# A change to a kernel

A Trainium2 kernel in raw Bass. Each change is traced through the code before it is run; then its result is given, and at the end why.

## The inputs

From the reference program:

~~~python
D_MODEL = 1024
BATCH = 1
SEQ = 256
DEPTH = 2
HEAD_DIM = 64
N_HEADS = 4
MIX_WIDTH = N_HEADS * HEAD_DIM
N_BRANCH = 4
NORM_EPS = 1e-6
MASK_VALUE = -1e30
SB_QBLOCK = 128
RWKV_DECAY_LORA = 64
RWKV_AAA_LORA = 64
RWKV_MV_LORA = 32
RWKV_GATE_LORA = 128
RWKV_GN_EPS = 64e-5
MOBA_BLOCK = 256
MOBA_TOPK = 3
MOBA_QCHUNK = 32
ROPE_THETA = 500000.0
ROPE_DIM = HEAD_DIM // 4
HGRN_CHUNK = 16
D_FF = -(-(8 * D_MODEL) // (3 * 256)) * 256
SB_COLS = 3 * MIX_WIDTH
RWKV_COLS = 3 * MIX_WIDTH + RWKV_DECAY_LORA + RWKV_AAA_LORA + RWKV_GATE_LORA
MOBA_COLS = 3 * MIX_WIDTH
HGRN_COLS = 4 * MIX_WIDTH
SB_OFF = 0
RWKV_OFF = SB_OFF + SB_COLS
MOBA_OFF = RWKV_OFF + RWKV_COLS
HGRN_OFF = MOBA_OFF + MOBA_COLS
GATE_OFF = HGRN_OFF + HGRN_COLS
IN_COLS = GATE_OFF + N_BRANCH * D_MODEL
DEPTH_2 = 1
GRID_W = 64
CTX_LEN = 256
MLA_HEADS = 8
QK_NOPE = 128
QK_ROPE = 64
V_DIM = 128
Q_LORA = 384
KV_LORA = 256
ROPE_BASE = 10000.0
ROPE_PAIRS = QK_ROPE // 4
Q_BLOCK = 128
ML_HEADS = 4
def setup_inputs(seed=0):
    out = dict(first_inputs(seed))
    for name, value in second_inputs(seed + 1).items():
        if name != "x":
            out[name + "_2"] = value
    return out
def setup_inputs(seed=0):
    import zlib
    import numpy as np
    out = dict(_drawn_inputs(seed))
    spreads = {}
    factors = {'rwkv_k_k': 5.491,
     'rwkv_gn_w': 5.96,
     'rwkv_gn_b': 6.034,
     'rwkv_v0': 5.82,
     'hgrn_gn_g': 6.109,
     'final_g': 2.674,
     'ctx_2': 3.308,
     'b_mod_2': 3.99,
     'norm1_2': 8.0,
     'q_norm_2': 8.0,
     'w_uq_2': 3.894,
     'kv_norm_2': 8.0,
     'conv_b_2': 8.0,
     'ml_norm_2': 8.0,
     'ml_skip_2': 8.0,
     'norm2_2': 8.0,
     'final_norm_2': 2.803}
    for name, (base, spread) in spreads.items():
        noise = np.random.default_rng([zlib.crc32(name.encode()), seed]).standard_normal(out[name].shape)
        drawn = base * np.exp(spread * noise) if base else spread * noise
        out[name] = jnp.asarray(drawn.astype(out[name].dtype))
    for name, factor in factors.items():
        out[name] = (out[name] * factor).astype(out[name].dtype)
    return out
~~~

## The kernel

This version passes the check below. Parts that the changes do not touch are left out, as marked.

~~~python
from contextlib import ExitStack
import numpy as np
import concourse.bass as bass
from concourse import mybir
ALU = mybir.AluOpType
ACT = mybir.ActivationFunctionType
F32 = mybir.dt.float32
I32 = mybir.dt.int32
U32 = mybir.dt.uint32
AX = mybir.AxisListType.X
L = 2
DFF = 2816
# ... lines 13 to 17 left out
IN1 = 7680
# ... lines 19 to 22 left out
EARLY, LATE = 1856, 528
def constants():
# ... lines 25 to 27 left out
    parts = {}
# ... lines 29 to 60 left out
    ch = np.arange(128) % 64
# ... lines 62 to 74 left out
    row = np.repeat(np.arange(4, dtype=np.float32), 64)
# ... lines 76 to 128 left out
class Line:
# ... lines 130 to 136 left out
    def mark(self, *names):
        for name in names:
            assert not self.final or self.table[name] == (self.sem, self.n), name
            self.table[name] = (self.sem, self.n)
    def wait_ge(self, *names):
        for name in names:
            if name is None or (not self.final and name not in self.table):
                continue
            self.wait_at(*self.table[name])
# ... lines 146 to 155 left out
    def ts(self, out, x, s1, op0, s2=None, op1=None):
        self.own()
        if s2 is None:
            return self.e.tensor_scalar(out, x, s1, None, op0)
        return self.e.tensor_scalar(out, x, s1, s2, op0, op1)
# ... lines 161 to 163 left out
    def cp(self, out, x):
        self.own()
        return self.e.tensor_copy(out, x)
    def recip(self, out, x):
        self.own()
        return self.e.reciprocal(out, x)
# ... lines 170 to 175 left out
    def act(self, out, x, f, scale=1.0, bias=None, accum=None):
        self.own()
        kw = {}
        if bias is not None:
            kw["bias"] = bias
        if accum is not None:
            kw["accum_out"] = accum
        return self.e.activation(out, x, f, scale=scale, **kw)
# ... lines 184 to 188 left out
    def group3(self, out, parts, first=True, end=True):
# ... lines 190 to 192 left out
    def then_inc(self, sem, n):
        return self
class Counter:
    def wait_ge(self, sem, value):
        return Counted()
# ... lines 198 to 201 left out
    transpose = activation = tensor_tensor = tensor_scalar = scalar_tensor_tensor = tensor_copy = one
    tensor_reduce = reciprocal = memset = dma_start = max = max_index = match_replace = preload_act_table = one
# ... lines 204 to 212 stand in the diff
                continue
            for _ in range(plan[min(n, len(plan) - 1)] if mixers else 1):
# ... lines 215 to 220 stand in the diff
    with ExitStack() as ctx:
        sem = lambda n: ctx.enter_context(nc.semaphore(n))
# ... lines 223 to 226 left out
        cst0 = ctx.enter_context(nc.sbuf_tensor("cst0", list(a["cst0"].shape), F32))
# ... lines 228 to 248 left out
        def alloc(*shape):
            n = int(np.prod(shape))
            o = place["top"]
            if o < LOW < o + n:
                o = LOW
            place["top"] = o + n
            assert place["top"] <= ARENA, (place["top"], ARENA)
            return shaped(low[:, o:o + n] if o < LOW else high[:, o - LOW:o - LOW + n], shape)
# ... lines 257 to 270 left out
        def pc(key, i=0, n=1):
            return col[:, ooff[key] + i:ooff[key] + i + n]
# ... lines 273 to 276 left out
        mod = alloc(48, 2)
        cc = alloc(8, 2)
        late = alloc(LATE)
# ... lines 280 to 289 left out
        lb = alloc(L, 2)
        oml = alloc(L, 2)
        noml = alloc(L, 2)
        oka = alloc(L, 2)
        dl = alloc(2)
        ha0 = alloc(L, 2)
# ... lines 296 to 300 left out
        B = Space()
        B.mg = alloc(8, 256)
        B.xg = B.mg
        B.gates = alloc(8, 256)
        ys = [alloc(2, 256) for _ in range(3)]
        ys = [ys[0], ys[0], ys[1], ys[2]]
        B.rs = alloc(256)
        B.h = alloc(8, 256)
        B.tm = alloc(2, 256)
        B.sqk = alloc(4, 256)
        B.sv = alloc(2, 256)
        B.mqk = alloc(4, 256)
        B.mv = alloc(2, 256)
        B.hq = alloc(2, 256)
        B.hf = alloc(2, 256)
        B.hi = alloc(2, 256)
        B.hg = alloc(2, 256)
        mark = place["top"]
        R = Space()
        R.rp = alloc(8, 257)
        R.p = alloc(8, 256)
        R.r, R.k, R.v = R.p[:, 0:2, :], R.p[:, 2:4, :], R.p[:, 4:6, :]
# ... lines 323 to 330 stand in the diff
        R.vg = halves(mm_[:, 256:768])
        R.dv = halves(mm_[:, 768:1280])
        R.kk = alloc(2, 256)
        R.t1 = alloc(2, 256)
        R.t2 = alloc(2, 256)
        R.bo = alloc(2, 256)
        R.ec = alloc(2, 256)
        R.ene = alloc(4, 256)
        R.en, R.ee = R.ene[:, 0:2, :], R.ene[:, 2:4, :]
        R.AR = alloc(2, 2, 2, 128)
        R.KB = alloc(2, 2, 256)
        R.em = alloc(2, 2)
        R.Vt = alloc(2, 256)
        R.KBt = alloc(2, 256)
        R.Lm = alloc(8, 128)
        R.Lq = R.Lm.rearrange("p (j q) n -> p j q n", q=2)
        R.D = flat(R.rp)[:, 0:1024].rearrange("p (a n) -> p a n", a=8)
        R.DT = flat(R.rp)[:, 1024:2048].rearrange("p (a n) -> p a n", a=8)
        R.X = flat(R.ene).rearrange("p (a n) -> p a n", a=8)
        R.S = alloc(2, 2, 64)
        R.Wt = alloc(256)
        R.U = alloc(256)
        R.y = alloc(2, 256)
        R.st = alloc(2, 8)
        free_to(mark)
        gx = [B.gates] + [alloc(8, 256) for _ in range(2)]
        H = Space()
        H.key = alloc(2, 256)
        H.lf = alloc(2, 256)
        H.lfT = alloc(2, 256)
        H.E = alloc(2, 2, 256)
        H.ST = alloc(8, 128)
        H.STt = alloc(4, 128)
        H.y = alloc(2, 256)
        H.tmp = alloc(2, 256)
        H.st = alloc(2, 8)
# ... lines 367 to 378 left out
        F.buf = [ralloc(2, 2048) for _ in range(3)]
# ... lines 380 to 400 left out
        T.buf = [ralloc(2, 2048) for _ in range(3)]
# ... lines 402 to 410 left out
        T.kn = alloc(8, 512)
# ... lines 412 to 424 left out
        T.g3 = alloc(512)
# ... lines 426 to 477 left out
        ps = lambda name: banks[bank_of.get(name, 0)][:, :]
        wslot = lambda name: slots[slot_of.get(name, 0)]
        IN1 = [("hq", 2560, 512, "cccc"), ("hg", 3072, 512, "01cc"), ("sq", 0, 512, "cccc"), ("sv", 512, 256, "01"),
               ("mq", 1792, 512, "cccc"), ("mv", 2304, 256, "01")]
        gate_col = lambda n, ch: 3584 + 1024 * n + 512 * ch
# ... lines 483 to 489 stand in the diff
        v2 = lambda b: b[:, :].rearrange("p (a n) -> p a n", a=2)
# ... lines 491 to 502 left out
        for nm, c0, w, N in IN2:
            for s0 in range(0, w, 512):
                parts = [(o, min(256, w - o)) for o in range(s0, min(w, s0 + 512), 256)]
# ... lines 506 to 519 left out
        def sync_program(S):
            turn = {"n": 0}
# ... lines 522 to 534 left out
            def columns(name, view, c0, w):
                k = view.shape[0] // 128
                load(name, (lambda t: t[:, 0:k * w].rearrange("p (k n) -> p k n", k=k),
                            view[:, c0:c0 + w].rearrange("(k p) n -> p k n", p=128)))
            def units(l, c0, w, n):
                columns(f"{l}w{c0}", a["w_in"][l], c0, w)
                for _ in range(n):
                    yield
                    yield
# ... lines 544 to 552 stand in the diff
                        load(f"mod{g3}{kq}", (lambda t: t.rearrange("p (k n) -> p k n", k=2),
# ... lines 554 to 559 stand in the diff
            def none(n):
                for _ in range(n):
                    yield
            S.e.dma_start(cst0[:, :], a["cst0"]).then_inc(s_first, 16)
            for l in range(L):
                for ch in (1, 0):
                    columns(f"{l}w{768 + 512 * ch}", a["w_in"][l], 768 + 512 * ch, 512)
                if l == 0:
# ... lines 568 to 577 stand in the diff
                    columns(f"{l}o{half}", a["w_out"][l], 512 * half, 512)
                for j in FJOBS:
                    if j[0] == "f" and j[2] == 0:
                        load(fname(l, j), *[(lambda t, z=z: t.rearrange("p (z k n) -> p z k n", z=2, k=8)[:, z],
                                             a[nm][l][:, 256 * j[1]:256 * j[1] + 256]
                                             .rearrange("(k p) n -> p k n", p=128))
                                            for z, nm in enumerate(("w_ffn_gate", "w_ffn_up"))])
# ... lines 585 to 622 left out
        def tensor_program(PE):
            turn = {"m": 0, "p": 0, "f": 0}
# ... lines 625 to 627 left out
            def take_bank(i, made, release):
                PE.wait_ge(freed.get(i))
                bank_of[made] = i
                freed[i] = release
                return banks[i]
            def take(kind, made, release):
                which = pool[kind]
                turn[kind] += 1
                return take_bank(which[(turn[kind] - 1) % len(which)], made, release)
            def transposes(lst):
                for o, z in lst:
                    k = z.shape[0]
                    ins = PE.e.transpose(o, z, ident[0:k, 0:k])
                return ins
# ... lines 642 to 647 left out
            def units(l, nm, c0, w, parts):
                wt = halves(wslot(f"{l}w{c0}")[:, 0:8 * w], 8)
                PE.wait_ge(f"{l}w{c0}")
                o = 0
                for i, kind in enumerate(parts):
                    b = take("p", f"{l}{nm}{i}.ps", f"{l}{nm}{i}.out")
                    if kind == "c":
                        out = b[:, 0:256]
                        prs = [(wt[:, j, o:o + 128], B.h[:, j, :]) for j in range(8)]
                        o += 128
                    else:
                        t = int(kind)
                        out = b[:, 0:256]
                        prs = [(B.h[:, j, 128 * t:128 * t + 128], wt[:, j, o:o + 256]) for j in range(8)]
                        o += 256 if t == 1 else 0
                    PE.group(out, prs[0:4], end=False)
                    yield
                    PE.group(out, prs[4:8], first=False).then_inc(*PE(f"{l}{nm}{i}.ps"))
                    yield
                PE.mark(f"{l}w{c0}.used")
# ... lines 668 to 680 stand in the diff
                        for k in range(2):
                            for j in range(4):
# ... lines 683 to 693 stand in the diff
            def rwkv(l):
                PE.wait_ge(f"{l}th", f"{l}th1")
# ... lines 696 to 704 left out
                PE.wait_ge(f"{l}sg")
# ... lines 706 to 787 left out
                for t in range(2):
# ... lines 789 to 817 left out
                    if t == 0:
                        b = take("m", f"{l}S.ps", f"{l}S")
                        for hd in range(4):
                            po, i = 64 * (hd % 2), hd // 2
                            ins = PE.group(b[po:po + 64, 64 * i:64 * i + 64],
                                           [(R.KBt[:, 0, 64 * hd:64 * hd + 64], R.U[:, 64 * hd:64 * hd + 64]),
# ... lines 824 to 829 stand in the diff
                            for t in range(2) for i in range(2)]).then_inc(*PE(f"{l}yT.ps"))
                yield
            def stick(l):
# ... lines 833 to 862 left out
            def moba(l):
# ... lines 864 to 868 left out
                for hd in range(4):
# ... lines 870 to 887 left out
                    PE.e.matmul(out[:, 128:256], vh(1), M.PT[:, hd, 256:384], start=False, stop=True).then_inc(
# ... lines 889 to 899 stand in the diff
                    po, n = 64 * (hd % 2), at_(hd, t)
                    ins = one(bs[n // 4][:, 128 * (n % 4):128 * (n % 4) + 128],
                              H.key[po:po + 64, hd // 2, 128 * t:128 * t + 128],
                              B.hq[po:po + 64, hd // 2, 128 * t:128 * t + 128])
                ins.then_inc(*PE(f"{l}hs.ps"))
                PE.wait_ge(f"{l}lfT")
# ... lines 906 to 934 left out
                for t in range(2):
                    for hd in range(4):
                        prs = [(H.ST[:, at_(hd, t), :], B.hi[:, t, 64 * hd:64 * hd + 64])]
                        if t:
                            prs.append((H.STt[:, 2 * (hd % 2) + hd // 2, :], B.hi[:, 0, 64 * hd:64 * hd + 64]))
                        ins = PE.group(b[:, 256 * t + 64 * hd:256 * t + 64 * hd + 64], prs)
                ins.then_inc(*PE(f"{l}hy.ps"))
            def hgrn_turned(l):
                PE.wait_ge(f"{l}hn")
# ... lines 944 to 953 stand in the diff
                PE.mark(f"{l}b{n}.used")
            def project(name, wname, w, z, N, widths, o, kind="p"):
                for i, m in enumerate(widths):
                    b = take(kind, f"{name}{i}.ps", f"{name}{i}")
                    PE.wait_ge(wname)
                    PE.group(b[0:m, 0:N], [(w[:, j, o:o + m], z[:, j, 0:N]) for j in range(w.shape[1])]).then_inc(
# ... lines 960 to 965 stand in the diff
                    kn = fwidth(j) // (256 if j[0] == "f" else 512)
                    bf = F.buf[m % 3]
                    wh, wl = (halves(bf[:, q, 0:fwidth(j)], kn) for q in range(2))
# ... lines 969 to 997 left out
            for l in range(L):
                pool["m"], pool["p"] = [0, 1, 2, 3, 4], [5, 6, 7]
                rw = rwkv(l)
                for n, i in enumerate(RP):
# ... lines 1002 to 1014 left out
                    if n in EARLY_STEPS[l]:
                        if l == 0:
# ... lines 1017 to 1029 stand in the diff
                    for m in range(4):
                        i = 4 * half + m
                        PE.wait_ge(f"{l}o{half}", f"{l}mg")
                        b = take("m", f"{l}xo{i}.ps", f"{l}xo{i}")
                        PE.group(b[:, 0:256], [(w[:, j, 128 * m:128 * m + 128], B.mg[:, j, :])
# ... lines 1035 to 1268 left out
            def row(name, column, hh):
# ... lines 1270 to 1273 left out
            between = {("gate", i): (lambda i=i: rest_of_tokens(i)) for i in range(8)}
# ... lines 1275 to 1324 left out
        def scalar_program(A):
            Exp, Ln, Copy, Tanh = ACT.Exp, ACT.Ln, ACT.Copy, ACT.Tanh
# ... lines 1327 to 1334 left out
            def evict(l, nm, i, out, f=Copy, scale=1.0, bias=None, name=None):
                A.wait_ge(f"{l}{nm}{i}.ps")
                A.act(out, ps(f"{l}{nm}{i}.ps")[:, 0:256], f, scale=scale, bias=bias).then_inc(
                    *A(name or f"{l}{nm}{i}.out"))
            def input_unit(l, nm, i):
# ... lines 1340 to 1355 left out
                if nm == "mv":
                    evict(l, nm, i, B.mv[:, i, :])
            def late(n, done):
                for i in range(n):
                    yield
                    if i:
                        done(i - 1)
                    yield
                done(n - 1)
# ... lines 1365 to 1373 stand in the diff
            def rwkv(l):
                A.wait_ge(f"{l}p6")
                A.act(R.th[0:64, :], R.p[0:64, 6, :], Tanh).then_inc(*A(f"{l}th"))
                A.wait_ge(f"{l}lw.ps")
                A.act(R.lw, v2(ps(f"{l}lw.ps")), Tanh, scale=0.5).then_inc(*A(f"{l}lw.out"))
                A.wait_ge(f"{l}av.ps", "ha0")
                for i in range(2):
                    A.act(R.av[:, i, :], ps(f"{l}av.ps")[:, 256 * i:256 * i + 256], Tanh, scale=0.5,
                          bias=ha0[:, l, i:i + 1]).then_inc(*A())
                A.mark(f"{l}av.out")
                A.wait_ge(f"{l}p7")
                A.act(R.sg, R.p[:, 7, :], Tanh, scale=0.5).then_inc(*A(f"{l}sg.out"))
                yield
                A.wait_ge(f"{l}g.ps")
                take_copy(R.g, v2(ps(f"{l}g.ps"))).then_inc(*A(f"{l}g"))
                yield
                if l:
                    yield
                    A.wait_ge(f"{l}vg.ps")
                    for i in range(2):
                        A.act(R.vg[:, i, :], ps(f"{l}vg.ps")[:, 256 * i:256 * i + 256], Tanh, scale=0.5,
                              bias=hv0[:, i:i + 1]).then_inc(*A())
# ... lines 1396 to 1403 stand in the diff
                A.act(R.ec, v2(ps(f"{l}wc.ps")), Exp).then_inc(*A())
                A.act(R.en, v2(ps(f"{l}wc.ps")), Exp, scale=-1.0).then_inc(*A())
                A.act(R.ee, v2(ps(f"{l}we.ps")), Exp).then_inc(*A(f"{l}ee"))
                yield
                A.wait_ge(f"{l}Vt.ps")
                take_copy(R.Vt, v2(ps(f"{l}Vt.ps"))).then_inc(*A(f"{l}Vt"))
# ... lines 1410 to 1419 stand in the diff
                    A.wait_ge(f"{l}sz{hd}.ps")
                    A.act(K.az[:, hd, :], ps(f"{l}sz{hd}.ps")[:, 0:384], ACT.Abs).then_inc(*A(f"{l}az{hd}"))
                    yield
                A.act(K.az, K.az, Exp, scale=-1.0).then_inc(*A())
                A.act(K.az, K.az, Ln, bias=misc(0)).then_inc(*A(f"{l}az"))
                yield
                yield
                for hd in range(4):
                    A.wait_ge(f"{l}sa{hd}.ps")
                    A.act(K.az[:, hd, :], ps(f"{l}sa{hd}.ps")[:, 0:384], Exp).then_inc(*A(f"{l}sa{hd}"))
                    yield
                    yield
            def moba(l):
                yield
                for hd in range(4):
                    A.wait_ge(f"{l}mm{hd}")
                    for t, (lo, hi_) in enumerate(((0, 128), (128, 384))):
                        A.act(M.P[:, hd, lo:hi_], ps(f"{l}ms{hd}.ps")[:, lo:hi_], Exp, bias=M.st[:, hd, t, 1:2],
                              accum=M.st[:, hd, t, 2:3]).then_inc(*A())
                    A.mark(f"{l}mp{hd}")
                    yield
                    A.wait_ge(f"{l}mt{hd}.ps")
                    take_copy(M.PT[:, hd, :], ps(f"{l}mt{hd}.ps")[:, 0:384]).then_inc(*A(f"{l}mt{hd}"))
# ... lines 1443 to 1451 stand in the diff
                    if lev > 1:
                        A.wait_ge(f"{l}hl{lev - 2}.ps")
                    A.act(H.E[:, lev % 2, :, :], v2(ps(f"{l}he{lev}.ps")), Exp).then_inc(*A(f"{l}he{lev}"))
                    yield
                A.wait_ge(f"{l}hvar")
                A.act(H.st[:, 1, :], H.st[:, 1, :], Ln, scale=1.0 / 64, bias=misc(1)).then_inc(*A())
                A.act(H.st[:, 1, :], H.st[:, 1, :], Exp, scale=-0.5).then_inc(*A(f"{l}hrs"))
# ... lines 1459 to 1479 left out
            def begin(l, i, name):
                A.wait_ge(name)
                A.act(B.xg[:, i, :], x[:, i, :], Copy, scale=pc(("norm1_g", l), i)).then_inc(*A(f"{l}xg{i}"))
                A.act(B.gates[:, i, :], x[:, i, :], ACT.Square, scale=1.0 / 32).then_inc(*A())
# ... lines 1484 to 1486 left out
            for l in range(L):
                if l == 0:
                    for i in range(4, 8):
                        A.act(B.xg[:, i, :], x[:, i, :], Copy, scale=pc(("norm1_g", 0), i)).then_inc(*A(f"0xg{i}"))
                    squares("0n1", B.gates, x, 1024)
# ... lines 1492 to 1508 stand in the diff
                for i in range(8):
                    A.wait_ge(f"{l}xo{i}")
                    A.act(fr(F.hh[:, i, :]), x[:, i, :], Copy, scale=pc(("norm2_g", l), i)).then_inc(*A(f"{l}n2.hi{i}"))
                    A.act(F.sq[:, i, :], x[:, i, :], ACT.Square, scale=1.0 / 32).then_inc(*A())
                A.mark(f"{l}n2.sq")
                ffn(l)
                if l + 1 < L:
# ... lines 1516 to 1683 left out
            for t in range(2):
# ... lines 1685 to 1689 left out
                A.act(E.sr[:, t, 3:4], E.sr[:, t, 2:3], ACT.Sqrt, scale=1.0 / 1024, bias=misc(1)).then_inc(*A(f"ort{t}"))
        def vector_program(V):
            mul, add, sub, big = ALU.mult, ALU.add, ALU.subtract, ALU.max
# ... lines 1693 to 1700 left out
            def one_plus_inverse(z, name=None):
                V.ts(z, z, 1.0, add).then_inc(*V())
                V.recip(z, z).then_inc(*V(name) if name else V())
            def late(n, done):
                for i in range(n):
                    yield
                    if i:
                        done(i - 1)
                    yield
                done(n - 1)
            def none(n):
                for _ in range(n):
                    yield
            def input_unit(l, nm, i):
                if nm == "hg" and i > 1:
                    hg = B.hg[:, i - 2, :]
# ... lines 1717 to 1723 stand in the diff
                    yield from none(3)
                    V.wait_ge(f"mod{g3}.ps")
# ... lines 1726 to 1731 stand in the diff
                        m0 = 4 * (4 * g3 + j)
                        V.tt(mod[:, m0:m0 + 4, :], tv[:, :, j, :],
                             pc("b_mod_2", m0, 4).unsqueeze(2).to_broadcast([128, 4, 2]), add).then_inc(*V())
                    V.mark(f"mod{g3}.out")
                    yield
# ... lines 1737 to 1750 left out
            def rwkv(l):
# ... lines 1752 to 1754 left out
                V.wait_ge(f"{l}sg.out")
                V.ts(R.sg, R.sg, 0.5, mul, 0.5, add).then_inc(*V(f"{l}sg"))
# ... lines 1757 to 1759 left out
                if l == 0:
                    V.cp(vfirst, R.v).then_inc(*V(f"{l}v"))
                else:
                    V.wait_ge(f"{l}vv.ps")
                    V.cp(R.vv[0:32, :], ps(f"{l}vv.ps")[0:32, 0:256]).then_inc(*V(f"{l}vv"))
# ... lines 1765 to 1770 left out
                for i in range(2):
# ... lines 1772 to 1780 stand in the diff
                V.tt(R.k, R.k, R.t1, mul).then_inc(*V())
                for i in range(2):
                    V.stt(R.t1[:, i, :], R.r[:, i, :], pc(("rwkv_r_k", l), i), R.k[:, i, :], mul, mul).then_inc(*V())
# ... lines 1784 to 1786 left out
                V.tt(R.bo, v2(ps(f"{l}bo.ps")), R.v, mul).then_inc(*V(f"{l}bo"))
# ... lines 1788 to 1790 left out
                V.recip(R.em, chk(R.ee)[:, :, :, 0]).then_inc(*V())
# ... lines 1792 to 1794 left out
                V.tt(R.t1, R.kk, R.av, mul).then_inc(*V())
                V.tt(R.KB[:, 0, :, :], R.t1, R.en, mul).then_inc(*V())
# ... lines 1797 to 1803 left out
                for q in range(2):
                    V.wait_ge(f"{l}L{q}.ps")
# ... lines 1806 to 1827 left out
                for t in range(2):
                    for q in range(2):
                        V.wait_ge(f"{l}W{t}{q}.ps")
                        V.cp(byq(R.Wt)[:, :, q, :], halves(ps(f"{l}W{t}{q}.ps")[:, 0:128])).then_inc(*V(f"{l}W{t}{q}"))
                    yield
                    V.wait_ge(f"{l}U{t}.ps")
                    V.cp(R.U, ps(f"{l}U{t}.ps")[:, 0:256]).then_inc(*V(f"{l}U{t}"))
                    yield
                    for q in range(2):
                        V.wait_ge(f"{l}y{t}{q}.ps")
                        V.cp(byq(R.y[:, t, :])[:, :, q, :], halves(ps(f"{l}y{t}{q}.ps")[:, 0:128])).then_inc(
                            *V(f"{l}y{t}{q}"))
                    if t == 0:
# ... lines 1841 to 1844 left out
                            V.ts(R.S[:, 1, i, :], R.S[:, 0, i, :], R.em[:, i, 1:2], mul).then_inc(*V())
# ... lines 1846 to 1851 stand in the diff
                    V.ts(ys[1][:, i, :], v2(ps(f"{l}yT.ps"))[:, i, :], pc(("rwkv_gn_w", l), i), mul,
                         pc(("rwkv_gn_b", l), i), add).then_inc(*V())
# ... lines 1854 to 1857 left out
            def stick(l):
                for hd in range(4):
                    V.wait_ge(f"{l}az{hd}")
                    V.ts(K.lk[:, hd, :], ps(f"{l}sz{hd}.ps")[:, 0:384], 0.0, big).then_inc(*V(f"{l}lk{hd}"))
                    yield
                yield
                V.wait_ge(f"{l}az")
                V.tt(K.lk, K.lk, K.az, add).then_inc(*V())
                V.tt(K.lk, K.lk, c("nm").unsqueeze(1).to_broadcast([128, 4, 384]), mul).then_inc(*V(f"{l}lk"))
                yield
                for hd in range(4):
                    po = 64 * (hd % 2)
                    yield
                    V.wait_ge(f"{l}so{hd}.ps")
                    V.cp(ys[0][po:po + 64, hd // 2, :], ps(f"{l}so{hd}.ps")[po:po + 64, 0:256]).then_inc(
                        *V(f"{l}so{hd}"))
                    yield
                V.mark(f"{l}ys0")
            def moba(l):
# ... lines 1877 to 1883 left out
                for hd in range(4):
                    po = 64 * (hd % 2)
                    V.wait_ge(f"{l}ms{hd}.ps")
                    for t, (lo, hi_) in enumerate(((0, 128), (128, 384))):
                        V.reduce(M.st[:, hd, t, 0:1], ps(f"{l}ms{hd}.ps")[:, lo:hi_], big).then_inc(*V())
# ... lines 1889 to 1891 left out
                    V.recip(M.st[:, hd, :, 0:1], M.st[:, hd, :, 2:3]).then_inc(*V())
                    for t, (lo, hi_) in enumerate(((0, 128), (128, 384))):
# ... lines 1894 to 1897 left out
                    V.cp(ys[2][po:po + 64, hd // 2, :], ps(f"{l}mo{hd}.ps")[po:po + 64, 0:256]).then_inc(
                        *V(f"{l}mo{hd}"))
# ... lines 1900 to 1912 stand in the diff
                    V.tt(H.ST[:, 4 * n:4 * n + 4, :], v4(ps(f"{l}hs{n}.ps")), idb, mul).then_inc(*V(f"{l}hs{n}"))
                yield
                def placed(lev):
                    V.wait_ge(f"{l}hl{lev}.ps")
                    if lev < 7:
                        mk = c("levt", lev).unsqueeze(1).to_broadcast([128, 4, 128]).bitcast(I32)
                        for n in range(2):
                            V.own()
                            V.e.copy_predicated(H.ST[:, 4 * n:4 * n + 4, :], mk, v4(ps(f"{l}hl{lev}{n}.ps"))).then_inc(
                                *V(f"{l}hl{lev}{n}"))
                    else:
                        for n in range(2):
                            V.cp(H.STt[:, 2 * n:2 * n + 2, :], halves(ps(f"{l}hl{lev}{n}.ps")[:, 0:256])).then_inc(
# ... lines 1926 to 1939 left out
                V.cp(H.y, v2(ps(f"{l}hy.ps"))).then_inc(*V(f"{l}hy"))
                variances(f"{l}h", H.y, False, H.tmp, H.st)
            def hgrn_turned(l):
                V.wait_ge(f"{l}hyT.ps")
                for i in range(2):
# ... lines 1945 to 1952 stand in the diff
                        V.stt(B.mg[:, m, :], B.mg[:, m, :], 1.0, b, add, mul).then_inc(*V(f"{l}b{n}{m}"))
                    else:
                        V.stt(B.tm[:, m % 2, :], buf[:, m, :], 1.0, b, add, mul).then_inc(*V(f"{l}b{n}{m}"))
                        V.tt(B.mg[:, m, :], B.mg[:, m, :], B.tm[:, m % 2, :], add).then_inc(*V())
# ... lines 1957 to 1966 left out
            def ffn(l):
                rsb = F.rs.unsqueeze(1).to_broadcast([128, 2, 256])
                for m, j in enumerate(FJOBS):
                    if m + 2 < len(FJOBS):
                        split(l, m + 2)
                    if j[0] == "f":
                        ch, z = j[1], j[2]
                        V.wait_ge(f"{l}f{ch}.{z}.ps", f"{l}n2.rs")
                        if z == 0:
                            V.tt(v2(F.tmp[:, 0, :]), v2(ps(f"{l}f{ch}.0.ps")), rsb, mul).then_inc(*V(f"{l}ev{ch}.0"))
                        else:
                            V.tt(v2(F.up), v2(ps(f"{l}f{ch}.1.ps")), rsb, mul).then_inc(*V(f"{l}ev{ch}.1"))
# ... lines 1979 to 1990 left out
            V.tt(dl, pc(("hgrn_lb_logits", 1), 0, 2), pc(("hgrn_lb_logits", 0), 0, 2), sub).then_inc(*V("dl"))
            def prepared():
                V.memset(lb[:, 0, :], 0.0).then_inc(*V())
                V.wait_ge("lb")
                V.ts(oml, lb, -1.0, mul, 1.0, add).then_inc(*V())
# ... lines 1996 to 2005 stand in the diff
                    one_plus_inverse(cc[:, :, z])
                    V.tt(cc[:, :, z], cc[:, :, z], pc(k_, 0, 8), mul).then_inc(*V())
                V.mark("cc")
            for l in range(L):
                if l == 0:
                    V.tt(B.xg[:, 0:4, :], x[:, 0:4, :], pc(("norm1_g", 0), 0, 4).unsqueeze(2).to_broadcast([128, 4, 256]),
# ... lines 2012 to 2014 left out
                rw = rwkv(l)
                for n, i in enumerate(RP):
                    V.stt(B.h[:, n, :], x[:, n, :], pc(("norm1_g", l), n), B.rs, mul, mul).then_inc(*V(f"{l}h{n}"))
                    V.wait_ge(f"{l}rp{i}.ps")
                    V.tt(R.rp[:, i, 1:257], ps(f"{l}rp{i}.ps")[:, 0:256], B.rs, mul).then_inc(*V(f"{l}rp{i}"))
# ... lines 2020 to 2044 stand in the diff
                    V.wait_ge(f"{l}xo{i}.ps")
                    V.stt(x[:, i, :], ps(f"{l}xo{i}.ps")[:, 0:256], 0.5, x[:, i, :], mul, add).then_inc(*V(f"{l}xo{i}"))
                    V.wait_ge(f"{l}n2.hi{i}")
                    V.stt(fr(F.hl[:, i, :]), x[:, i, :], pc(("norm2_g", l), i), F.hh[:, i, :], mul, sub).then_inc(
# ... lines 2049 to 2056 left out
            V.ts(sc1, mod[:, 8:16, :], 1.0, add).then_inc(*V())
            V.ts(sc2, mod[:, 32:40, 0], 1.0, add).then_inc(*V())
            def context():
# ... lines 2060 to 2063 left out
                for i in range(8):
                    V.stt(T.ymla[:, i, :], T.ctxT[:, i, :], pc("norm1_2", i), T.kpe[:, 0:256], mul, mul).then_inc(*V())
                    V.ts(T.ymla[:, i, :], T.ymla[:, i, :], sc1[:, i, 1:2], mul, mod[:, i, 1:2], add).then_inc(*V())
# ... lines 2067 to 2337 left out
        def _(e):
            start("sp", e, s_out, sync_program)
        @block.scalar
        def _(e):
            start("a", e, s_a, scalar_program)
        @block.vector
        def _(e):
            start("v", e, s_v, vector_program)
# ... lines 2346 to 2356 stand in the diff
    return np.ascontiguousarray(np.asarray(v).reshape(256, 8, 128).transpose(2, 1, 0).reshape(128, 2048))
# ... lines 2358 to 2360 left out
def pack_early(inputs, first):
    out = np.zeros((128, EARLY), np.float32)
    for l in range(L):
# ... lines 2364 to 2412 left out
~~~

## The check

Each version is built for the chip and then run in the instruction-level simulator with its race detector on. The run must end, and the outputs must be finite and agree with the reference within bounds. A version can fail by a data race, a semaphore race, a deadlock, NaN or inf, wrong values, a read of memory that it has not written, or a refusal by the build. The simulator fills memory that was never written with NaN and refuses most reads of bytes that still belong to an earlier tile.

## Change 1, to the kernel above

~~~diff
--- before.py
+++ after.py
@@ -204,9 +204,9 @@
     copy_predicated = tensor_tensor_scan = one
 def fr(ap):
     return ap.bitcast(mybir.dt.float32r)
-def mix(mixers, fill, plan):
-    mixers, fill, n = list(mixers), list(fill), 0
-    while mixers or fill:
+def mix(mixers, fill, plan, rest=True):
+    mixers, n = list(mixers), 0
+    while mixers or (fill and rest):
         for gx in list(mixers) or [None]:
             if gx is not None and next(gx, "end") == "end":
                 mixers.remove(gx)
@@ -215,6 +215,12 @@
                 while fill and next(fill[0], "end") == "end":
                     fill.pop(0)
             n += 1
+def woven(parts, other, counts):
+    for part, n in zip(parts, counts):
+        yield from part
+        for _ in range(n):
+            next(other, None)
+            yield
 class Space:
     pass
 def build(nc, a, outs, coff, ooff, ocols):
@@ -323,8 +329,8 @@
         R.th = alloc(256)
         R.lw = alloc(2, 256)
         R.av = alloc(2, 256)
+        R.sg = alloc(256)
         R.g = alloc(2, 256)
-        R.sg = alloc(256)
         R.M4 = alloc(8, 512)
         mm_ = flat(R.M4)
         R.vv = mm_[:, 0:256]
@@ -483,7 +489,7 @@
         at_ = lambda hd, t: 4 * (hd % 2) + 2 * (hd // 2) + t
         hchunks = [(2 * i + q, t) for i in range(2) for t in range(2) for q in range(2)]
         RP = [6, 7, 4, 5, 2, 3, 0, 1]
-        EARLY_STEPS = ((3, 5), (3, 5, 6, 7))
+        EARLY_STEPS = ((4, 6), (4, 5, 6, 7))
         hc = [(hd, t) for t in range(2) for hd in range(4)]
         bc8 = lambda z: z.unsqueeze(1).to_broadcast([128, 8, 128])
         v4 = lambda b: b[:, :].rearrange("p (a n) -> p a n", a=4)
@@ -544,9 +550,8 @@
             def proj(l):
                 for nm, c0, w, parts in IN1:
                     yield from units(l, c0, w, len(parts))
-            def gate(l, n):
-                for ch in range(2):
-                    yield from units(l, gate_col(n, ch), 512, 4)
+            def gate(l, n, ch):
+                yield from units(l, gate_col(n, ch), 512, 4)
             def modulation(l):
                 for g3 in MOD_PARTS[l]:
                     for kq in range(4):
@@ -554,6 +559,7 @@
                                               a["w_mod_2"][0][256 * kq:256 * kq + 256, 2048 * g3:2048 * g3 + 2048]
                                               .rearrange("(k p) n -> p k n", p=128)))
                         yield
+                    yield
             def branch(l, n):
                 load(f"{l}b{n}", (lambda t: t[:, 0:2048].rearrange("p (k n) -> p k n", k=2),
                                   a["w_branch"][l, n].rearrange("(k p) n -> p k n", p=128)))
@@ -568,10 +574,14 @@
                     S.e.dma_start(early, a["early"]).then_inc(s_par, 16)
                     S.e.dma_start(late, a["late"]).then_inc(s_par, 16)
                     table["par"] = (s_par, 32)
-                mix([none(RW_STEPS)], [proj(l), gate(l, 1), gate(l, 0)], RW_PLAN)
+                mods = modulation(l)
+                fill = [proj(l)] + [gate(l, n, ch) for n in (1, 0) for ch in range(2)]
+                fill += [woven([gate(l, n, ch) for n in (2, 3) for ch in range(2)], mods, MOD_COUNTS[l])]
+                mix([none(RW_STEPS)], fill, RW_PLAN, False)
                 branch(l, 1)
-                mix([none(HG_STEPS), none(SB_STEPS), none(MO_STEPS)], [gate(l, 2), gate(l, 3), modulation(l)],
-                    MX_PLAN[l])
+                mix([none(HG_STEPS), none(SB_STEPS), none(MO_STEPS)], fill, MX_PLAN[l])
+                for _ in mods:
+                    pass
                 for n in (0, 2, 3):
                     branch(l, n)
                 for half in range(2):
@@ -668,13 +678,12 @@
             def proj(l):
                 for nm, c0, w, parts in IN1:
                     yield from units(l, nm, c0, w, parts)
-            def gate(l, n):
-                for ch in range(2):
-                    yield from units(l, f"g{n}{ch}", gate_col(n, ch), 512, "cccc")
+            def gate(l, n, ch):
+                yield from units(l, f"g{n}{ch}", gate_col(n, ch), 512, "cccc")
             def modulation(l):
                 PE.wait_ge("cc")
                 for g3 in MOD_PARTS[l]:
-                    b = take("p", f"mod{g3}.ps", f"mod{g3}.row")
+                    b = take_bank(5, f"mod{g3}.ps", f"mod{g3}.row")
                     for kq in range(4):
                         w = wslot(f"mod{g3}{kq}").rearrange("p (k j n) -> p k j n", k=2, j=4)
                         PE.wait_ge(f"mod{g3}{kq}")
@@ -683,11 +692,11 @@
                                 ins = PE.e.matmul(b[32 * j:32 * j + 2, :], cc[:, 2 * kq + k, :], w[:, k, j, :],
                                                   start=kq == 0 and k == 0, stop=kq == 3 and k == 1)
                         ins.then_inc(*PE(f"mod{g3}{kq}.used"))
-                        if kq < 3:
-                            yield
-                    PE.mark(f"mod{g3}.ps")
+                        if kq == 3:
+                            PE.mark(f"mod{g3}.ps")
+                        yield
                     PE.wait_ge(f"mod{g3}.row")
-                    b = take("p", f"mod{g3}.t", f"mod{g3}.out")
+                    b = take_bank(5, f"mod{g3}.t", f"mod{g3}.out")
                     transposes([(b[:, 128 * i:128 * i + 128], mrow[:, 128 * i:128 * i + 128])
                                 for i in range(4)]).then_inc(*PE(f"mod{g3}.t"))
                     yield
@@ -824,6 +833,12 @@
                                             (R.KBt[:, 1, 64 * hd:64 * hd + 64], R.Vt[:, 0, 64 * hd:64 * hd + 64])])
                         ins.then_inc(*PE(f"{l}S.ps"))
                         yield
+                yield
+                yield
+                PE.wait_ge(f"{l}lf")
+                b = take("m", f"{l}lfT.ps", f"{l}lfT")
+                transposes([(v2(b)[:, t, 128 * i:128 * i + 128], H.lf[:, i, 128 * t:128 * t + 128])
+                            for t in range(2) for i in range(2)]).then_inc(*PE(f"{l}lfT.ps"))
                 PE.wait_ge(f"{l}yn")
                 b = take("m", f"{l}yT.ps", f"{l}yT")
                 transposes([(v2(b)[:, i, 128 * t:128 * t + 128], R.y[:, t, 128 * i:128 * i + 128])
@@ -889,11 +904,6 @@
                         *PE(f"{l}mo{hd}.ps"))
                     yield
             def hgrn(l):
-                PE.wait_ge(f"{l}lf")
-                b = take("m", f"{l}lfT.ps", f"{l}lfT")
-                transposes([(v2(b)[:, t, 128 * i:128 * i + 128], H.lf[:, i, 128 * t:128 * t + 128])
-                            for t in range(2) for i in range(2)]).then_inc(*PE(f"{l}lfT.ps"))
-                yield
                 bs = [take("m", f"{l}hs{n}.ps", f"{l}hs{n}") for n in range(2)]
                 PE.wait_ge(f"{l}key")
                 for hd, t in hchunks:
@@ -944,10 +954,12 @@
                 b = take("m", f"{l}hyT.ps", f"{l}hyT")
                 transposes([(v2(b)[:, i, 128 * t:128 * t + 128], H.y[:, t, 128 * i:128 * i + 128])
                             for t in range(2) for i in range(2)]).then_inc(*PE(f"{l}hyT.ps"))
-            def branch(l, n):
+            def branch(l, n, between=None):
                 w = halves(wslot(f"{l}b{n}")[:, 0:2048])
                 PE.wait_ge(f"{l}b{n}", f"{l}ys{n}")
                 for m in range(8):
+                    if m == 4 and between is not None:
+                        between(l)
                     b = take("p", f"{l}b{n}{m}.ps", f"{l}b{n}{m}")
                     PE.group(b[:, 0:256], [(w[:, j, 128 * m:128 * m + 128], ys[n][:, j, :]) for j in range(2)]).then_inc(
                         *PE(f"{l}b{n}{m}.ps"))
@@ -960,6 +972,7 @@
                         *PE(f"{name}{i}.ps"))
                     o += m
             def ffn(l):
+                turn["f"] = 0
                 for m, j in enumerate(FJOBS):
                     if m == 1:
                         sums(f"{l}n2", F.sq, 8, 256)
@@ -1017,13 +1030,17 @@
                             PE.wait_ge("par")
                         next(rw)
                 PE.wait_ge(f"{l}h7")
-                mix([rw], [proj(l), gate(l, 1), gate(l, 0)], RW_PLAN)
+                mods = modulation(l)
+                fill = [proj(l)] + [gate(l, n, ch) for n in (1, 0) for ch in range(2)]
+                fill += [woven([gate(l, n, ch) for n in (2, 3) for ch in range(2)], mods, MOD_COUNTS[l])]
+                mix([rw], fill, RW_PLAN, False)
                 branch(l, 1)
-                pool["m"], pool["p"] = [0, 1, 2, 3, 4, 5], [6, 7]
-                mix([hgrn(l), stick(l), moba(l)], [gate(l, 2), gate(l, 3), modulation(l)], MX_PLAN[l])
+                pool["m"], pool["p"] = [0, 1, 2, 3, 4], [6, 7]
+                mix([hgrn(l), stick(l), moba(l)], fill, MX_PLAN[l])
                 branch(l, 0)
-                branch(l, 2)
-                hgrn_turned(l)
+                for _ in mods:
+                    pass
+                branch(l, 2, hgrn_turned)
                 branch(l, 3)
                 for half in range(2):
                     w = halves(wslot(f"{l}o{half}")[:, 0:4096], 8)
@@ -1365,9 +1382,9 @@
             def proj(l):
                 for nm, c0, w, parts in IN1:
                     yield from late(len(parts), lambda i, nm=nm: input_unit(l, nm, i))
-            def gate(l, n, buf):
-                for ch in range(2):
-                    yield from late(4, lambda i, ch=ch: evict(l, f"g{n}{ch}", i, buf[:, 4 * ch + i, :], Tanh, scale=0.5))
+            def gate(l, n, ch):
+                buf = B.mg if n == 1 else gx[max(n - 1, 0)]
+                yield from late(4, lambda i: evict(l, f"g{n}{ch}", i, buf[:, 4 * ch + i, :], Tanh, scale=0.5))
             def none(n):
                 for _ in range(n):
                     yield
@@ -1396,8 +1413,14 @@
                     A.mark(f"{l}vg")
                     yield
                 A.wait_ge(f"{l}kn.ps")
-                A.act(R.t2, v2(ps(f"{l}kn.ps")), ACT.Sqrt).then_inc(*A(f"{l}kn"))
-                yield
+                A.wait_ge(f"{l}kmax")
+                A.act(R.t2, R.t2, Ln).then_inc(*A())
+                A.act(R.t1, R.t2, Exp, scale=-0.5).then_inc(*A(f"{l}kn"))
+                yield
+                if l == 0:
+                    A.act(lb[:, 1, :], dl, ACT.Sigmoid).then_inc(*A("lb"))
+                    for z, k_ in enumerate(("c_2", "c_ctx_2")):
+                        A.act(cc[:, :, z], pc(k_, 0, 8), Exp, scale=-1.0).then_inc(*A(f"cc{z}"))
                 yield
                 yield
                 A.wait_ge(f"{l}we.ps")
@@ -1410,10 +1433,14 @@
                 A.wait_ge(f"{l}KBt.ps")
                 take_copy(R.KBt, v2(ps(f"{l}KBt.ps"))).then_inc(*A(f"{l}KBt"))
                 yield
-                yield from none(4 + 1 + 24 + 2 + 1 + 2)
+                yield from none(4 + 1 + 24)
+                A.wait_ge(f"{l}key")
+                A.act(H.lf, H.lf, Ln).then_inc(*A(f"{l}lf"))
+                yield from none(6)
                 A.wait_ge(f"{l}yvar")
                 A.act(R.st[:, 1, :], R.st[:, 1, :], Ln, scale=1.0 / 64, bias=misc(2)).then_inc(*A())
                 A.act(R.st[:, 1, :], R.st[:, 1, :], Exp, scale=-0.5).then_inc(*A(f"{l}yrs"))
+                yield
                 yield
             def stick(l):
                 for hd in range(4):
@@ -1443,9 +1470,6 @@
                     yield
                     yield
             def hgrn(l):
-                A.wait_ge(f"{l}key")
-                A.act(H.lf, H.lf, Ln).then_inc(*A(f"{l}lf"))
-                yield
                 yield
                 for lev in range(8):
                     A.wait_ge(f"{l}he{lev}.ps")
@@ -1492,17 +1516,16 @@
                 inverse_root(f"{l}n1", B.rs)
                 if l == 0:
                     A.wait_ge("par", "dl")
-                    A.act(lb[:, 1, :], dl, ACT.Sigmoid).then_inc(*A("lb"))
-                    for z, k_ in enumerate(("c_2", "c_ctx_2")):
-                        A.act(cc[:, :, z], pc(k_, 0, 8), Exp, scale=-1.0).then_inc(*A(f"cc{z}"))
                 rw = rwkv(l)
                 for n in range(8):
                     if n in EARLY_STEPS[l]:
                         next(rw)
-                mix([rw], [proj(l), gate(l, 1, B.mg), gate(l, 0, B.gates)], RW_PLAN)
+                mods = none(MOD_STEPS[l])
+                fill = [proj(l)] + [gate(l, n, ch) for n in (1, 0) for ch in range(2)]
+                fill += [woven([gate(l, n, ch) for n in (2, 3) for ch in range(2)], mods, MOD_COUNTS[l])]
+                mix([rw], fill, RW_PLAN, False)
                 A.wait_ge(f"{l}ys1")
-                mix([hgrn(l), stick(l), moba(l)], [gate(l, n, gx[n - 1]) for n in (2, 3)] + [none(MOD_STEPS[l])],
-                    MX_PLAN[l])
+                mix([hgrn(l), stick(l), moba(l)], fill, MX_PLAN[l])
                 A.wait_ge(f"{l}mg")
                 split(l, 0)
                 split(l, 1)
@@ -1717,7 +1740,7 @@
                     V.wait_ge(f"{l}hg{i}.th")
                     V.stt(hg, hg, 1.0, ps(f"{l}hg{i}.ps")[:, 0:256], add, mul).then_inc(*V(f"{l}hg{i}.out"))
             def proj(l):
-                for nm, c0, w, parts in IN1:
+                for nm, c0, w, parts in IN1[:2]:
                     yield from late(len(parts), lambda i, nm=nm: input_unit(l, nm, i))
             def modulation(l):
                 for g3 in MOD_PARTS[l]:
@@ -1726,6 +1749,7 @@
                     for j in range(4):
                         V.cp(mrow[32 * j:32 * j + 2, :], ps(f"mod{g3}.ps")[32 * j:32 * j + 2, :]).then_inc(*V())
                     V.mark(f"mod{g3}.row")
+                    yield
                     V.wait_ge(f"mod{g3}.t")
                     tv = ps(f"mod{g3}.t")[:, :].rearrange("p (i j z) -> p i j z", i=4, j=4)[:, :, :, 0:2]
                     for j in range(4):
@@ -1772,9 +1796,9 @@
                     V.ts(R.kk[:, i, :], R.k[:, i, :], pc(("rwkv_k_k", l), i), mul).then_inc(*V())
                 V.tt(R.t1, R.kk, R.kk, mul).then_inc(*V(f"{l}kk2"))
                 yield
+                V.wait_ge(f"{l}kn.ps")
+                V.ts(R.t2, v2(ps(f"{l}kn.ps")), 1e-24, big).then_inc(*V(f"{l}kmax"))
                 V.wait_ge(f"{l}kn")
-                V.ts(R.t2, R.t2, 1e-12, big).then_inc(*V())
-                V.recip(R.t1, R.t2).then_inc(*V())
                 V.tt(R.kk, R.kk, R.t1, mul).then_inc(*V())
                 for i in range(2):
                     V.ts(R.t1[:, i, :], R.av[:, i, :], pc(("rwkv_k_a", l), i), mul, oka[:, l, i:i + 1], add).then_inc(*V())
@@ -1846,6 +1870,10 @@
                         V.mark(f"{l}S")
                         yield
                 variances(f"{l}y", R.y, True, halves(flat(R.Lm[:, 0:4, :])), R.st)
+                yield
+                yield
+                V.wait_ge(f"{l}lfT.ps")
+                V.cp(H.lfT, v2(ps(f"{l}lfT.ps"))).then_inc(*V(f"{l}lfT"))
                 normed(f"{l}y", R.y, R.st)
                 V.wait_ge(f"{l}yT.ps")
                 for i in range(2):
@@ -1900,13 +1928,6 @@
                     yield
                 V.mark(f"{l}ys2")
             def hgrn(l):
-                for i in range(2):
-                    V.ts(H.key[:, i, :], B.hf[:, i, :], noml[:, l, i:i + 1], mul, oml[:, l, i:i + 1], add).then_inc(*V())
-                    V.ts(H.lf[:, i, :], B.hf[:, i, :], oml[:, l, i:i + 1], mul, lb[:, l, i:i + 1], add).then_inc(*V())
-                V.mark(f"{l}key")
-                V.wait_ge(f"{l}lfT.ps")
-                V.cp(H.lfT, v2(ps(f"{l}lfT.ps"))).then_inc(*V(f"{l}lfT"))
-                yield
                 idb = c("ident").unsqueeze(1).to_broadcast([128, 4, 128])
                 V.wait_ge(f"{l}hs.ps")
                 for n in range(2):
@@ -1945,8 +1966,10 @@
                     V.stt(ys[3][:, i, :], v2(ps(f"{l}hyT.ps"))[:, i, :], hgn[:, l, i:i + 1], B.hg[:, i, :], mul,
                           mul).then_inc(*V())
                 V.mark(f"{l}hyT", f"{l}ys3")
-            def branch(l, n, buf):
+            def branch(l, n, buf, between=None):
                 for m in range(8):
+                    if m == 4 and between is not None:
+                        between(l)
                     V.wait_ge(f"{l}b{n}{m}.ps", f"{l}g{n}13.out")
                     b = ps(f"{l}b{n}{m}.ps")[:, 0:256]
                     if n == 1:
@@ -1996,10 +2019,7 @@
                 V.ts(noml, oml, -1.0, mul).then_inc(*V())
                 V.ts(hv0, pc("rwkv_v0", 0, 2), 0.5, mul).then_inc(*V())
                 for l in range(L):
-                    V.ts(ha0[:, l, :], pc(("rwkv_a0", l), 0, 2), 0.5, mul).then_inc(*V())
                     V.ts(hgn[:, l, :], pc(("hgrn_gn_g", l), 0, 2), 0.5, mul).then_inc(*V())
-                    V.ts(oka[:, l, :], pc(("rwkv_k_a", l), 0, 2), -1.0, mul, 1.0, add).then_inc(*V())
-                V.mark("ha0")
                 V.memset(mrow, 0.0).then_inc(*V())
                 for z, k_ in enumerate(("c_2", "c_ctx_2")):
                     V.wait_ge(f"cc{z}")
@@ -2020,25 +2040,39 @@
                     V.tt(R.p[:, i, :], R.rp[:, i, 0:256], R.rp[:, i, 1:257], sub).then_inc(*V())
                     V.stt(R.p[:, i, :], R.p[:, i, :], pc(("rwkv_mu", l), i), R.rp[:, i, 1:257], mul, add).then_inc(
                         *V(f"{l}p{i}"))
-                    if l == 0 and n == 2:
-                        V.wait_ge("par")
-                        prepared()
+                    if l == 0 and n == 1:
+                        for z in range(L):
+                            V.ts(ha0[:, z, :], pc(("rwkv_a0", z), 0, 2), 0.5, mul).then_inc(*V())
+                            V.ts(oka[:, z, :], pc(("rwkv_k_a", z), 0, 2), -1.0, mul, 1.0, add).then_inc(*V())
+                        V.mark("ha0")
                     if n in EARLY_STEPS[l]:
                         next(rw)
                 def forget_gates():
-                    yield from none(4)
+                    if l == 0:
+                        prepared()
                     for i in range(2):
+                        yield from none(2)
                         V.wait_ge(f"{l}hq{2 + i}.out")
                         one_plus_inverse(B.hf[:, i, :])
+                    for i in range(2):
                         yield from none(2)
-                    yield from none(8)
-                mix([rw], [proj(l), forget_gates(), none(16)], RW_PLAN)
+                        V.ts(H.key[:, i, :], B.hf[:, i, :], noml[:, l, i:i + 1], mul, oml[:, l, i:i + 1],
+                             add).then_inc(*V())
+                        V.ts(H.lf[:, i, :], B.hf[:, i, :], oml[:, l, i:i + 1], mul, lb[:, l, i:i + 1],
+                             add).then_inc(*V())
+                    V.mark(f"{l}key")
+                    yield from none(16)
+                mods = modulation(l)
+                fill = [proj(l), forget_gates(), none(32)]
+                fill += [woven([none(8) for _ in range(4)], mods, MOD_COUNTS[l])]
+                mix([rw], fill, RW_PLAN, False)
                 branch(l, 1, None)
-                mix([hgrn(l), stick(l), moba(l)], [none(16), none(16), modulation(l)], MX_PLAN[l])
+                mix([hgrn(l), stick(l), moba(l)], fill, MX_PLAN[l])
                 branch(l, 0, gx[0])
+                for _ in mods:
+                    pass
                 normed(f"{l}h", H.y, H.st)
-                branch(l, 2, gx[1])
-                hgrn_turned(l)
+                branch(l, 2, gx[1], hgrn_turned)
                 branch(l, 3, gx[2])
                 V.mark(f"{l}mg")
                 for i in range(8):
@@ -2346,11 +2380,12 @@
         @block.tensor
         def _(e):
             start("pe", e, s_pe, tensor_program)
-RW_STEPS, HG_STEPS, SB_STEPS, MO_STEPS = 40, 10, 14, 13
+RW_STEPS, HG_STEPS, SB_STEPS, MO_STEPS = 42, 9, 14, 13
 MOD_PARTS = ((0,), (1, 2))
-MOD_STEPS = (4, 8)
-RW_PLAN = [4, 2, 1, 2, 3, 1, 1, 1, 1, 3] + 24 * [1] + [1, 1, 1, 1, 1, 1, 4]
-MX_PLAN = [1], [1]
+MOD_STEPS = (5, 10)
+MOD_COUNTS = ((1, 1, 1, 1), (2, 2, 2, 3))
+RW_PLAN = [7, 2, 1, 4, 3, 1, 1, 1, 1, 3] + 24 * [1] + [1, 1, 1, 1, 1, 3, 3, 4]
+MX_PLAN = 10 * [2] + [1], 14 * [2] + [1]
 _NAMES = ["w_in", "w_branch", "w_out", "w_ffn_gate", "w_ffn_up", "w_ffn_down", "w_mod_2", "w_in_2", "w_uq_2", "w_ukv_2",
           "w_out_2", "w_e_gate_2", "w_e_up_2", "w_e_down_2"]
 def features_first(v):
~~~

### Trace

1. Hunks in order.
 - `mix` gains `rest` and works on the caller's `fill` list. `woven` is new.
 - `R.sg` and `R.g` swap places.
 - `EARLY_STEPS` becomes (4,6) and (4,5,6,7).
 - SP: `gate` is per `ch`, `modulation` gets a fifth yield, and one fill list spans two mixes.
 - PE: modulation is pinned to bank 5; `lfT` moves from `hgrn` to the end of `rwkv`; `branch` takes `between`; `turn["f"]` is reset; pool m becomes banks 0-4 in the second mix.
 - ACT: the kn step becomes Ln and Exp; `lb` and `cc` move into `rwkv`; `H.lf` Ln moves into `rwkv`.
 - DVE: `proj` covers two units; key, lf and lfT move into the rwkv phase; `prepared` runs later; `ha0` and `oka` run at n == 1; the wait on `par` is gone.
 - Step counts and plans change.

2. Do the step counts agree? ACT enters the first mix at its kn segment on both layers: l=0 has spent two segments early, l=1 four. Steps 0-4 are kn, lb/cc, empty, we, and Vt with KBt. `none(29)` is steps 5-33. The key wait falls in step 34, and `none(6)` covers 34-39. yvar is step 40, the extra yield is 41, and step 42 ends. That is 42, equal to `RW_STEPS`. `RW_PLAN` has 10+24+8 = 42 entries summing to 23+24+15 = 62.

3. Where does the fill stop after 62 draws? `proj` has 20 parts, so 40 yields on PE, ACT and SP. On DVE it is 16 plus `forget_gates` 4+4+16 = 24, also 40. Four gates for n = 1, 0 add 32, reaching 72. The stop lies six draws into gate 0, ch 0. PE has then finished parts 0-2 exactly, with no half group open. Gates 2 and 3, which write `gx[1]` and `gx[2]` over `R.rp` and `R.p`, are not reached before ACT's `A.wait_ge(f"{l}ys1")`.

4. Does `branch(l, 1)` hang on the unevicted part 2? ACT has run done(0) and done(1) only, and the part's bank is among 5-7. `branch` on PE waits for its `.out`. ACT waits only for ys1, which the vector engine finishes before its own branch. It then steps `hgrn`, whose first segment is a bare yield, and takes two fills; the second runs done(2). The gate needed by branch 1, `g113.out`, is emitted at draw 56, below 62. No cycle.

5. Second mix: l=0 has 72+32+4 = 108 fill yields, 46 remaining; the 36 mixer steps draw 10·2+26 = 46. l=1 has 113, 51 remaining; 14·2+22 = 50, and the `[None]` loop draws the rest. `HG_STEPS` 9 matches ACT's one yield plus eight levels.

6. Modulation: PE yields four times for kq and once after the transposes. DVE yields 3, one after `.row`, one after `.out`. SP yields 4+1. All are 5 per part, matching `MOD_STEPS` (5, 10). `.ps` and `.row` meet on draw 4, `.t` on draw 5. Counts sum to 4 of 5 and 9 of 10. The one left is drained after `branch(l, 0)` on both PE and DVE. On SP all its loads have already been issued, so the later branch loads are not out of order. Bank 5 is outside p = [6, 7] and m = [0..4], and `take_bank` waits for its former release.

7. Early `H` writes over live `R` bytes? Offsets from `mark` in elements, barring a jump at LOW:
 - R: rp 0-2056, p to 4104, th to 4360, lw to 4872, av to 5384, sg to 5640, g to 6152.
 - H: gx to 4096, key to 4608, lf to 5120, lfT to 5632.
 So key and lf cover the last 8 of `R.p`, th, lw and part of av; lfT covers av and sg but stops 8 elements before g. Without the swap g would have been hit while still needed.

8. When are key and lf written? The cumulative plan after step 4 is 17 draws. Draws 21-23 are step 9, and draw 24 is step 10. `forget_gates` starts at draw 16, treats hf at 18 and 20, and writes key/lf halves at 22 and 24. By A's count Vt and KBt are done at step 4. The vector engine's last printed use of av is `V.tt(R.t1, R.kk, R.av, mul)`, in the `em`/`KB` part before the L loop. PE's readers of lw precede `we.ps` → `ee` if `wc`/`we` consume lw. sg was consumed for `g.ps`. The exact matmul operands are left out; the printed semaphore chain orders them if they are so.

9. H.lf: ACT's Ln waits on `{l}key`; PE waits on `{l}lf` before transposing; DVE waits on `{l}lfT.ps`. PE issues lfT before it waits on `yn`, and DVE copies lfT before `normed`, which produces `yn`. No circular wait. `yrs` comes from ACT step 40 and needs only `yvar`, set before DVE's two yields.

10. Does the vector engine block at step 4 on a fill? Draw 15 waits on `hg2.th` and draw 16 on hg3. ACT issues these also in draws 15-16 at its step 4, after Vt and KBt. Those need KB, which DVE writes in its segment before the fills if its hidden yields line up with ACT's. Later counts support that: W, U and S at 34-38 and `variances` at 39. `prepared` at draw 16 waits on `lb` and `cc0`, `cc1`, issued at ACT step 1. `MX` readers of cc wait on `cc`.

11. Was the removed `par` wait protecting `ha0`? Its operands are `pc(...)`, slices of one `col`, and `dl`, `norm1_g` and `rwkv_mu` are read from `col` by DVE before the old wait. ACT reads `ha0` after its named wait. `hv0` is now written after `ha0`, but ACT reads it only at l=1, after waiting on later marks such as `0ys1` on the vector engine's count. Closed.

12. kn: DVE puts max(ss, 1e-24) into t2, ACT takes Ln, then Exp(-0.5·) into t1, which is 1/max(sqrt(ss), 1e-12): the same formula, finite. PE has finished reading t1 by `kn.ps`; ACT waits on `kmax` before writing it; DVE waits on `kn`. The PSUM operand is a single one, which the Trainium skill's PSUM page allows a VectorE instruction.

13. `between` in branch 2: PE waits on `hn` at m = 4. DVE's `normed` precedes its branch 2, and it also calls `hgrn_turned` at m = 4 before waiting on b24. ys3 is complete before branch 3. Closed. `gx[max(n - 1, 0)]` maps 0, 2, 3 to gx 0, 1, 2 as before.

14. Pool m shrinks from six to five while hgrn, stick and moba share it. A take then waits on the bank five takes back, roughly one round. Most takes of stick and moba are in left-out lines, so this order cannot be completed; printed consumers release in the same or following step. In fills, p was already [6, 7] there, and PE draw 2i needs only ACT draw 2i-1.

15. `EARLY_STEPS` moves the rwkv segments later, so th and sg inputs (p6, p7), v (p4, p5) and k (p3 at n = 5) are ready. `ha0` at n = 1 precedes n = 4. No early read.

16. Weighing: no printed line yields a failure. The riskiest new accesses are key, lf and lfT over th, lw, av and sg, closed by the vector engine's place in the order after `ee` and by the sg/g swap. The residual risk is a slot deadlock from five m banks, then a race in the overlay. The counts 42, 62, 46 and 5 all fit, so the forecast is a pass.

Verdict before the run: it passes the check (chance of passing: 77 in 100).

### Result

The version deadlocked.

~~~text
DeadlockException: Deadlock detected!
simulate(): machine quiescent with 40 timeline(s) still parked — deadlock:
  Core 0: ACT waits for PE, PE waits for ACT.
  Core 0: ACT is stuck at I-654 (EventSemaphore, just before kernel.py:183): s_pe_results (Sem100) is 97 and must be >= 106. PE I-6313 (Matmult, kernel.py:187) would add 1, but comes 1 instruction after I-6312, where PE is stuck
~~~

## Trying a fix

ACT waits for `s_pe_results` 106; PE has posted 97 and is parked on ACT before a Matmult. Steps 2 and 3 of the trace count 62 draws, but the new `RW_PLAN` sums to 24 + 24 + 15 = 63. After 40 `proj` and 16 gate-1 draws, seven fall in gate 0, ch 0. PE's seventh takes a bank for `g003` and issues only `prs[0:4]`. With `rest=False` the mix stops there. `branch(l, 1)` cycles banks 5 to 7 and its third take waits for `g003.out`. ACT gives that only after `g003.ps`, which PE posts in the second mix, after the branch. The 97 and 106 likely match two branch groups done and `g003.ps` nine posts on. A repair needs an even draw total on every engine; the shared plan's last entry moves no earlier draw. The second mix drains its fill, so has no such stop.

~~~diff
--- before.py
+++ after.py
@@ -2385,5 +2385,5 @@
 MOD_STEPS = (5, 10)
 MOD_COUNTS = ((1, 1, 1, 1), (2, 2, 2, 3))
-RW_PLAN = [7, 2, 1, 4, 3, 1, 1, 1, 1, 3] + 24 * [1] + [1, 1, 1, 1, 1, 3, 3, 4]
+RW_PLAN = [7, 2, 1, 4, 3, 1, 1, 1, 1, 3] + 24 * [1] + [1, 1, 1, 1, 1, 3, 3, 3]
 MX_PLAN = 10 * [2] + [1], 14 * [2] + [1]
 _NAMES = ["w_in", "w_branch", "w_out", "w_ffn_gate", "w_ffn_up", "w_ffn_down", "w_mod_2", "w_in_2", "w_uq_2", "w_ukv_2",
~~~

The sum becomes 62 on all engines and both layers, so PE stops after whole parts 0 to 2. The branch's third or earlier take may wait for part 2, whose `.ps` is already posted; ACT releases it in the second mix's first two draws, after a bare `hgrn` yield. Load order stays: `g01` is still loaded after `b1`. The second mix gets 46 and 51 draws. Five m banks there, with takers in left-out lines, could hide another deadlock. Chance of passing: 80 in 100.

The patched version passed the check.

The run confirms that a total of 62 removes the deadlock; the patched version was not run on a chip. The words "needs an even draw total on every engine" ask too much: the open bank belongs to PE's generator alone, and running the open unit to its end before `branch(l, 1)` would also close it. The patch cures the fault and gives up only one fill draw, moved to the second mix. Its "third or earlier take" is exactly the third. The "likely" reading of 97 and 106 rests on left-out `hgrn` lines. `RW_PLAN` remains hand-counted, and `mix` has no assertion against a stop inside a unit.

## Why change 1 failed

The deciding rule is in the code: `mix(..., False)` stops filling when the rwkv mixer ends, wherever the unit generator stands. A unit on PE takes its bank before its first yield and signals only before its second. Before the change, `mix` ran every filler of the first mix to its end, so `branch(l, 1)` never began behind an open unit, whatever the plan summed to. On a chip these in-order waits would hang too.

The trace in hindsight. Step 2 miscounted: the first ten plan entries sum to 24, not 23. Step 3 built on it: "PE has then finished parts 0-2 exactly, with no half group open." It posed the right question, and one more addition would have answered it the other way, because an odd total splits a two-yield PE unit here.

Step 4 then followed the wrong part, and its "No cycle" is false for this version. After the bare yield, ACT's first fill runs done(2) and its second done(3), which needs the half that PE has not issued.

Step 5's remainders were 45 and 50 in the failing version; its 46 and 51 hold for the patched version. Step 8, which numbers draws from 0, is right that draws 21 to 23 are step 9; its own numbers already put 24 draws in the first ten steps, against step 2. Step 14 looked for the slot deadlock in the five m banks of the second mix, whereas it sits in the p banks before that mix. Step 16 rested on the false count.

To carry over. When a filler generator may be cut off between two phases, sum the plan twice and see whether the cut splits a unit that has taken a bank but not signalled it. If it does, follow the bank rotation through the code issued before the generator resumes: the cut is fatal when that code comes round to the open bank.
